# A change to a kernel

A Trainium2 kernel in raw Bass. Each change is traced through the code before it is run; then its result is given, and at the end why.

## The inputs

From the reference program:

~~~python
D_MODEL = 1024
BATCH = 1
SEQ = 512
DEPTH = 1
PLE_DIM = 256
MLA_HEADS = 4
QK_NOPE_DIM = 128
QK_ROPE_DIM = 64
QK_HEAD_DIM = QK_NOPE_DIM + QK_ROPE_DIM
V_HEAD_DIM = 128
Q_LORA_RANK = 256
KV_LORA_RANK = 128
ROPE_THETA = 10000.0
MLA_WIDTH = MLA_HEADS * V_HEAD_DIM
Q_BLOCK = 128
MLSTM_HEADS = 4
MLSTM_HEAD_DIM = 128
MLSTM_WIDTH = MLSTM_HEADS * MLSTM_HEAD_DIM
CONV_WIDTH = 4
CHUNK = 64
D_MIX = MLA_WIDTH + MLSTM_WIDTH
IN_SIZES = (Q_LORA_RANK, KV_LORA_RANK, QK_ROPE_DIM, MLSTM_WIDTH, MLSTM_WIDTH, MLSTM_WIDTH, MLSTM_WIDTH, MLSTM_HEADS, MLSTM_HEADS)
D_IN = sum(IN_SIZES)
D_FF = ((8 * D_MODEL + 3 * 256 - 1) // (3 * 256)) * 256
EPS = 1e-6
DIFF_HEADS = 4
DIFF_HEAD_DIM = 64
DIFF_WIDTH = DIFF_HEADS * 2 * DIFF_HEAD_DIM
FOX_HEADS = 8
FOX_HEAD_DIM = 64
FOX_WIDTH = FOX_HEADS * FOX_HEAD_DIM
MIX_WIDTH = DIFF_WIDTH + FOX_WIDTH
IN_COLS = 3 * DIFF_WIDTH + 3 * FOX_WIDTH + FOX_HEADS
D_FF_2 = 4 * D_MODEL
N_BUCKETS = 32
MAX_DISTANCE = 128
NEG = -1e30
def setup_inputs(seed=0):
    out = dict(first_inputs(seed))
    for name, value in second_inputs(seed + 1).items():
        if name != "x":
            out[name + "_2"] = value
    return out
def setup_inputs(seed=0):
    import zlib
    import numpy as np
    out = dict(_drawn_inputs(seed))
    spreads = {}
    factors = {'q_norm': 4.841,
     'kv_norm': 2.756,
     'conv_b': 14.835,
     'gate_bias_i': 200.0,
     'b_f_2': 48.032,
     'lam_q1_2': 200.0,
     'lam_k1_2': 4.229,
     'lam_q2_2': 120.336,
     'lam_k2_2': 21.592,
     'subln_g_2': 2.743,
     'mlstm_norm': 5.226}
    for name, (base, spread) in spreads.items():
        noise = np.random.default_rng([zlib.crc32(name.encode()), seed]).standard_normal(out[name].shape)
        drawn = base * np.exp(spread * noise) if base else spread * noise
        out[name] = __import__('jax').numpy.asarray(drawn.astype(out[name].dtype))
    for name, factor in factors.items():
        out[name] = (out[name] * factor).astype(out[name].dtype)
    return out
~~~

## The kernel

This version passes the check below. Parts that the changes do not touch are left out, as marked.

~~~python
import math
from contextlib import ExitStack
import numpy as np
import concourse.bass as bass
from concourse import mybir
F32 = mybir.dt.float32
F32R = mybir.dt.float32r
I32 = mybir.dt.int32
ALU = mybir.AluOpType
ACT = mybir.ActivationFunctionType
AXIS_X = mybir.AxisListType.X
P = 128
# ... lines 13 to 15 left out
KD = D // P
EPS = 1e-6
NEG = -1e30
Q_RANK, KV_RANK, ROPE, NOPE, MLA_V, MLA_H = 256, 128, 64, 128, 128, 4
ML_H, ML_D, ML_W, TAPS = 4, 128, 512, 4
FF1 = 2816
KF1 = FF1 // P
PLE = 256
C_KV, C_ROPE = Q_RANK, Q_RANK + KV_RANK
C_MQ = C_ROPE + ROPE
C_MK, C_MV, C_MO, C_MI = (C_MQ + n * ML_W for n in (1, 2, 3, 4))
C_MF = C_MI + ML_H
MLA_SCALE = float(np.float32((NOPE + ROPE) ** -0.5))
ML_SCALE = float(np.float32(ML_D ** -0.5))
# ... lines 30 to 37 left out
BUCKETS, MAX_DISTANCE = 32, 128
BIAS_W = 2 * P
DOWN = 2.0 ** -32
CLAMP = 2.0 ** 58
OVERFLOWS = 2.0 ** 28.5
SMALLEST = 2.0 ** -50
# ... lines 44 to 52 stand in the diff
          ("up_0_rest", HALF2 - 4), ("down_0", 2 * KD), ("up_1", HALF2), ("down_1", 2 * KD)]
GROUP = 4
SLAB0, NSLABS = {}, 0
for _name, _n in PHASES:
    SLAB0[_name] = NSLABS
    NSLABS += _n
SLAB0["glu"], SLAB0["up_0"] = SLAB0["glu_rest"] - GROUP, SLAB0["up_0_rest"] - GROUP
OUT1 = [SLAB0["out1"] + n for n in range(KD)]
# ... lines 61 to 63 left out
def out_slot(slabs, m):
    return slabs[m] % 2
def used_by(slabs, m):
    return slabs[m] + 1
# ... lines 68 to 81 left out
for _n, (_name, _t, _a) in enumerate(NORMS):
# ... lines 83 to 99 left out
H0 = {"attn_post": 0, "attn_post_b": KD, "ffn_post": 2 * KD, "ple": 3 * KD, "post_2": 4 * KD, "post_2_b": 5 * KD, "mlp_post_2": 6 * KD}
U0 = [0, KD, 3 * KD, 4 * KD, 5 * KD]
SPLITS = ([f"mv{t}" for t in range(ST)] + ["kpe0", "kpe1"] + CONV[0:2] + ["cq0", "cq1", "ckv"] + CONV[2:]
          + ["qpe0"] + [f"v{t}" for t in range(ST)] + ["kn0", "qn0", "kn1", "qn1", "qpe1", "kn2", "kn3", "qn2", "qn3"] + ["p0", "p1"]
          + ["dq0", "dk0"] + [f"bias{h}" for h in range(4)] + [f"dv{t}" for t in range(ST)]
          + ["dq1", "dk1", "dq2", "dk2", "dq3", "dk3", "fq0", "fk0", "fq1", "fk1"]
          + ["ncum"] + [f"fv{t}" for t in range(ST)] + ["fq2", "fk2", "fq3", "fk3"])
SPLIT_NO = {name: n for n, name in enumerate(SPLITS)}
# ... lines 108 to 116 left out
            return a, v
        v -= HEADS[a] * ST
def halves(key, *steps):
    return {step: (key, n * KD // 2, (n + 1) * KD // 2) for n, step in enumerate(steps)}
def quarters(key, first):
# ... lines 122 to 128 stand in the diff
                  for key in EXPANDED}
EXPANSION_BLOCK = {"qpe0": 0, "qpe1": 2, "v0": 4, "v1": 4, "v2": 4, "v3": 4, "kn0": 0, "kn1": 1, "kn2": 2, "kn3": 3, "qn0": 4, "qn1": 6,
# ... lines 131 to 146 stand in the diff
    f = FILLS[a].get(step)
    return f[0] if f and f[1] == 0 else None
def fill_ended(a, step):
    f = FILLS[a].get(step)
    return f[0] if f and f[2] == (KD // 2 if f[0][:2] == "oa" else KD) else None
PROJECTED = ["dq0", "dk0", "dq1", "dk1", "dq2", "dk2", "dq3", "dk3", "fq0", "fk0", "fq1", "fk1", "fq2", "fk2", "fq3", "fk3"]
# ... lines 153 to 189 left out
    return slice(j * HALF, (j + 1) * HALF)
def operand_tiles(key):
    h = int(key[2])
    return (df_tiles(h) if key[0] == "d" else FX_TILES[h])[key[1]]
def low_tiles(key):
# ... lines 195 to 201 stand in the diff
def at(n, it, per):
    return it * per + n
def at_head(a, step, lag):
    first = 0
    for other in PASSES[a] if a in PASSES else PASSES["first"]:
# ... lines 207 to 213 left out
def plan_psum(sem):
    uses, freed = {}, {}
    def use(key, bank, full, free, turns=1, step=0):
        uses[key] = (bank, freed.get(bank), full)
        freed[bank] = (free[0], free[1] + (turns - 1) * step)
    def slab(name, n=0):
        return (sem.slab_used, SLAB0[name] + n + 1)
# ... lines 221 to 224 left out
        use(("stat", name), bank_of, (sem.stat_ready, n + 1), (sem.root_done, n + 1))
        use(("spread", name), bank_of, (sem.spread_ready, n + 1), (used, value))
    def fill(key):
        own = SECOND_FILL_BANK if key in SECOND_FILLS else STAT_BANK
        if key[:2] == "oa":
# ... lines 230 to 235 stand in the diff
            n = EXPANDED.index(key)
            filled = slab(EXPANSION_SLAB[key]) if key in LAST_EXPANSION else (sem.expanded, sum(k not in LAST_EXPANSION for k in EXPANDED[:n + 1]))
            use(key, own, filled, (sem.rope_read, 2 + int(key[3])) if key[:3] == "qpe" else split(key))
        elif key == "mlstat":
            use(("stat", "ml"), STAT_BANK, (sem.stat_ready, NORM_NO["ml"] + 1), (sem.ml_mean, 1))
        elif key[:6] == "mlnorm":
            h = int(key[6])
            filled = (sem.spread_ready, NORM_NO["ml"] + 1) if h == ML_H - 1 else (sem.ml_spread, h + 1)
            use(("spread", f"ml{h}"), own, filled, (sem.head_normed, h + 1))
        else:
            use(key, own, slab(key), (sem.projected, PROJECTED.index(key) + 1))
    def attention(g):
        for step in range(units_of(g) + LAG_TAIL[g]):
            if fill_begun(g, step) and fill_begun(g, step) not in SECOND_FILLS:
# ... lines 250 to 264 left out
    def second_fills(g):
        for step in range(units_of(g) + LAG_TAIL[g]):
            if fill_begun(g, step) in SECOND_FILLS:
                fill(fill_begun(g, step))
    for t in range(ST):
        use(f"mv{t}", t, slab("mv", 3), split(f"mv{t}"))
    stat("attn_pre", sem.rstd_copied, 1)
    use("rg", 4, slab("rg"), (sem.rope_read, 1))
    use("lambda", 6, (sem.lambda_ready, 1), (sem.lambda_exp, 1))
    for n, name in enumerate(("cq0", "cq1", "ckv")):
        use(name, (5, 6, 0)[n], slab(name), (sem.rank_copied, n + 1))
    for n, name in enumerate(DENSE):
# ... lines 277 to 279 left out
        taken = (sem.gate_in, int(name[2]) + 1) if name[1] == "o" else (sem.conv_in, CONV.index(name) + 1)
        use(name, (1, 2, 3, 5, 6, 0, 1, 2, 3, 0, 6, 5)[n], slab(name), taken)
# ... lines 282 to 285 left out
    for m in range(KD - 2):
        use(("out1", m, 0), 1 + m % 2, (sem.slab_used, used_by(OUT1, m)), (sem.out_copied, m + 1))
    for m in (KD - 2, KD - 1):
        use(("out1", m, 0), 1 + m % 2, (sem.part_done, m - KD + 3), (sem.out_copied, m + 1))
    for m in (KD - 2, KD - 1):
        use(("out1", m, 1), 4 + m % 2, (sem.slab_used, used_by(OUT1, m)), (sem.out_copied, m + 3))
# ... lines 292 to 300 left out
    for i in range(4):
        use(("glu", i), (5, 6, 2, 3)[i], (sem.slab_used, SLAB0["glu"] + i + 1), glu_free(i), KF1 // 2, 2)
    for i in range(2):
        use(("down1", i), i, (sem.slab_used, SLAB0["down1"] + 3 * i + 3), (sem.out_copied, KD + 2 + i + 1), 4, 2)
    stat("ffn_post", sem.y_scaled, Y0["ffn_post"] + KD)
    for n in range(KD):
        use(f"proj{n}", (2, 3, 4, 5, 6, 0, 1, 2)[n], (sem.slab_used, SLAB0["proj"] + n // 4 + 1), (sem.proj_done, n + 1))
    for m in range(KD):
        use(("ple", m), (3, 4, 5, 6, 0, 1, 3, 4)[m], (sem.slab_used, SLAB0["ple"] + max(GROUP, m + 1)), (sem.ple_sigmoid, m + 1))
    stat("pre_2", sem.rstd_copied, 3)
    for n, name in enumerate(("dq0", "dk0", "dq1")):
        use(name, (5, 6, 4)[n], slab(name), (sem.projected, n + 1))
    for t in range(ST):
        use(f"dv{t}", t, slab("dv", 3), split(f"dv{t}"))
# ... lines 315 to 317 left out
    for t in range(ST):
        use(f"fv{t}", (2, 6, 3, 4)[t], slab("fv", 3), split(f"fv{t}"))
# ... lines 320 to 352 left out
class Semaphores:
    def __init__(self, new):
        self.slab_hi = new("slab_hi")
        self.slab_lo = new("slab_lo")
# ... lines 357 to 394 left out
        self.out_gate = new("out_gate")
        self.gate_in = new("gate_in")
# ... lines 397 to 468 left out
def build(nc, xT, pT_in, pos_in, cols_in, square_in, onehot_in, relb_in, stream, out):
    scratch = nc.dram_tensor("bias_rows", [DF_H, S], F32, kind="Internal").ap()
    decay_rows = nc.dram_tensor("decay_rows", [ML_H, S], F32, kind="Internal").ap()
    with ExitStack() as ctx:
        def sb(name, shape, dt):
            return ctx.enter_context(nc.sbuf_tensor(name, shape, dt))
# ... lines 475 to 511 left out
        sem = Semaphores(lambda name: ctx.enter_context(nc.semaphore(name)))
# ... lines 513 to 521 left out
        def full(eng, key, it=0, step=0):
# ... lines 523 to 579 left out
        def _(sp):
# ... lines 581 to 596 left out
            def twice(h):
                sp.wait_ge(sem.operand_lo, SPLIT_NO[f"dk{h}"] + 1)
                for j in range(2):
                    own, other = head_rows(j), head_rows(1 - j)
                    for tile in (df_tiles(h)["k"][j], df_tiles(h)["low"][j]):
                        sp.dma_start(arena[other, tile].bitcast(F32), arena[own, tile].bitcast(F32)).then_inc(key_twice[h], 16)
            def fox_query(p):
                sp.wait_ge(sem.operand_hi, SPLIT_NO[f"fq{p}"] + 1)
                for j in range(2):
                    own = head_rows(j)
                    sp.dma_start(arena[own, FX_TILES[p]["one"][j]].bitcast(F32), arena[own, FX_TILES[p]["q"][j]].bitcast(F32)).then_inc(fox_query_set[p], 16)
            def fox_key(p):
                sp.wait_ge(sem.operand_hi, SPLIT_NO[f"fk{p}"] + 1)
                for j in range(2):
                    own, other = head_rows(j), head_rows(1 - j)
                    sp.dma_start(arena[other, FX_TILES[p]["k"][j]].bitcast(F32), arena[own, FX_TILES[p]["k"][j]].bitcast(F32)).then_inc(fox_key_set[p], 16)
# ... lines 613 to 659 left out
        def _(pool):
# ... lines 661 to 688 left out
            for h in GATE_TANH.values():
                pool.wait_ge(sem.out_tanh, h - 1)
                nc.gpsimd.tensor_scalar(t(MO + h), t(MO + h), 1.0, 0.5, ALU.add, ALU.mult).then_inc(sem.out_gate, 1)
            pool.wait_ge(sem.hidden_scaled, KF1)
# ... lines 693 to 713 left out
        def _(pe):
# ... lines 715 to 723 left out
            def slab(n, slot, blk, width=P):
                return [w[:, slot, blk * P:blk * P + width] for w in (w_hi, w_lo)]
# ... lines 726 to 1022 left out
            def out1(m, c, part_, between=None):
# ... lines 1024 to 1026 left out
                for k in range(KD // 2 if begun else KD):
# ... lines 1028 to 1030 left out
                    last = three(o[:, part_], slab(0, out_slot(OUT1, m), k), pair(MIX_HI + k, MIX_LO + k, cols_=part_), k == 0 and not begun, k == last_k)
# ... lines 1032 to 1039 left out
            for m in range(KD - 2):
                out1(m, 0, slice(0, S)).then_inc(sem.slab_used, 1)
            for m in (KD - 2, KD - 1):
                out1(m, 0, EARLY).then_inc(sem.part_done, 1)
            out1(KD - 2, 1, LATE, at_place(3, stat, "attn_post")).then_inc(sem.slab_used, 1)
            out1(KD - 1, 1, LATE, at_place(0, spread, "attn_post")).then_inc(sem.slab_used, 1)
# ... lines 1046 to 1053 left out
            def glu(it):
                for i in range(4):
# ... lines 1056 to 1059 left out
                    for k in range(KD):
                        last = three(o[:, :], slab(0, slot, k), u(k), k == 0, k == KD - 1)
# ... lines 1062 to 1068 left out
            with pe.Fori(3, KF1 // 2) as it:
                glu(it)
            def down1(it):
                for i in range(2):
                    o = None
                    for n in range(3):
                        slot = arrived("down1", 3 * i + n, it, 6)
                        if n == 0:
                            key = ("down1", i)
# ... lines 1078 to 1080 left out
                        for k in range(SLAB * n, min(SLAB * n + SLAB, KF1)):
                            if first_turn(it) and i == 0:
                                pe.wait_ge(sem.hidden_lo, k + 1)
                            last = three(o[:, :], slab(0, slot, k % SLAB), pair(k, KF1 + k), k == 0, k == KF1 - 1)
                        last.then_inc(sem.slab_used, 1)
            down1(0)
            with pe.Fori(1, KD // 2) as it:
                down1(it)
            pe.wait_ge(sem.operand_lo, SPLIT_NO["p1"] + 1)
            for n in range(2):
                slot = arrived("proj", n)
                for m in range(4):
                    last = features(f"proj{4 * n + m}", slot, 2 * m, [u(6), u(7)])
# ... lines 1094 to 1098 left out
            group([("ple", m) for m in range(GROUP)], "ple", 2)
            for m in range(GROUP, KD):
                features(("ple", m), arrived("ple", m), 0, [gate_u(k) for k in range(KD)]).then_inc(sem.slab_used, 1)
            def first_projection(key, fresh, places):
                slot, o = arrived(key), claim(key)
                for k in range(KD):
                    if fresh:
                        u_ready(3, k)
                    last = three(o[:, :], slab(0, slot, k), u(k), k == 0, k == KD - 1)
# ... lines 1108 to 1115 left out
            def df_score(n, h, i):
# ... lines 1117 to 1123 left out
                for j in range(2):
                    o = claim(("score", "df", n, j))
                    queries = arena[:, df_tiles(h)["q"][j], i * P:w]
                    pe.matmul(o[:, 0:w], queries, arena[:, df_tiles(h)["k"][j], 0:w], start=True, stop=False)
                    pe.matmul(o[:, 0:w], queries, arena[:, df_tiles(h)["low"][j], 0:w], start=False, stop=False)
# ... lines 1129 to 1138 left out
            for n in range(KD // 2):
                slot = arrived("fv", n)
                for k in (2 * n, 2 * n + 1):
                    for i in range(ST):
                        o = claim(f"fv{i}") if k == 0 else bank[uses[f"fv{i}"][0]]
                        x = [part_[:, k, i * P:(i + 1) * P] for part_ in (u_hi, u_lo)]
                        last = three(o[:, :], x, slab(0, slot, (k % 2) * ST, S), k == 0, k == KD - 1)
# ... lines 1146 to 1150 left out
            def fx_score(n, h, i):
# ... lines 1152 to 1160 left out
                for queries, keys in (("q", "k"), ("one", "low")):
                    pe.matmul(o[:, 0:w], arena[:, FX_TILES[p][queries][j], i * P:w], arena[:, FX_TILES[p][keys][j], 0:w],
                              start=queries == "q", stop=False)
                pe.matmul(o[:, i * P:w], ident_r, mask_r, start=False, stop=True).then_inc(sem.score_ready, 1)
            attention("fx", {"fx": fx_score}, {"fx": lambda h, j: [fx_values(j)[:, h * P + n * FX_D:h * P + (n + 1) * FX_D] for n in range(2)]}, fx_fill)
            def ob(m, c, part_, between=None):
# ... lines 1167 to 1169 left out
                for k in range(KD // 2):
                    if (m, c) == (0, 0):
                        pe.wait_ge(sem.mix_lo, FX_SPLIT[2 * k + 1] + 1)
                    last = three(o[:, part_], slab(0, out_slot(OUT2B, m // 2), m % 2 * (KD // 2) + k), pair(MIX_HI + 4 + k, MIX_LO + 4 + k, cols_=part_), k == 0, k == KD // 2 - 1)
# ... lines 1174 to 1192 left out
            for half in range(2):
                first_loop = 0 if half else GROUP // 2
                peeled = 1 if half else 3 * GROUP // 2
                def up(it, half=half, first_loop=first_loop):
                    for i in range(2):
# ... lines 1198 to 1203 left out
                        for k in range(KD):
                            last = three(o[:, :], slab(0, slot, k), u(k), k == 0, k == KD - 1)
# ... lines 1206 to 1214 left out
                def down(it, tiles_=range(2), half=half):
                    for i in tiles_:
                        o = None
                        for n in range(2):
# ... lines 1219 to 1225 left out
                            for k in range(SLAB * n, SLAB * n + SLAB):
                                if first_turn(it) and i == 0:
                                    pe.wait_ge(sem.hidden_lo, KF1 + half * HALF2 + k + 1)
                                last = three(o[:, :], slab(0, slot, k % SLAB), pair(k, HALF2 + k), k == 0, k == HALF2 - 1)
# ... lines 1230 to 1235 left out
            for c, part_ in enumerate(PARTS):
                o = claim(("last", c))
                for k in range(HALF2):
# ... lines 1239 to 1241 left out
                    last = three(o[:, part_], slab(0, slot, k % SLAB), pair(k, HALF2 + k, cols_=part_), k == 0, k == HALF2 - 1)
# ... lines 1243 to 1257 left out
        def _(act):
            def slab_hi(s, it=0, step=0):
                s += 1
                if isinstance(it, int) and at(s, it, step) >= NSLABS:
                    return
                act.wait_ge(slab_loaded[s % 2], at((s // 2 + 1) * 16, it, step // 2 * 16))
                if s >= 2:
                    act.wait_ge(sem.slab_used, at(s - 1, it, step))
                nc.scalar.activation(w_hi[:, s % 2], raw[:, s % 2], ACT.Copy).then_inc(sem.slab_hi, 1)
            def out_hi(slabs, m):
                slab_hi(slabs[m] - 1)
# ... lines 1269 to 1273 left out
            def stacked_hi(name, pair_, src, scale=1.0):
                for j in range(2):
                    own = head_rows(j)
                    ins = nc.scalar.activation(arena[own, pair_[j]], src[own, :], ACT.Copy, scale=scale)
                ins.then_inc(sem.operand_hi, 1)
            def root(name, width, eps="eps"):
                i = token_tiles(name)
                own = slice(i[0], i[-1] + 1)
                o = full(act, ("stat", name))
                sums = o[:, i[0] * P::P] if name == "mlp_post_2_b" else o[:, own]
                nc.scalar.activation(roots[:, RSTD0[name], own], sums, ACT.Sqrt, scale=1.0 / width, bias=col(eps)).then_inc(sem.root_done, 1)
# ... lines 1285 to 1309 left out
            def pre_hi_by_parts(r, name, norm, gain, between, begun=0):
                for c, part_ in enumerate(PARTS):
# ... lines 1312 to 1401 left out
            slab_hi(SLAB0[DENSE[0]])
            rank_square(2)
            def convolved(n):
                h, keys = n // 2, n % 2
                acc = conv_tile(n)
                act.wait_ge(sem.conv_done, n + 1)
                nc.scalar.activation(acc, acc, ACT.Silu).then_inc(sem.conv_silu, 1)
                act.wait_ge(sem.conv_silu, n + 1)
                operand_hi(CONV[n], ar((KH if keys else QH) + h), acc, ML_SCALE if keys else 1.0)
            def out_gates(*heads):
                for h in heads:
# ... lines 1413 to 1420 stand in the diff
                if name[1] == "o":
                    continue
                if name == "mq2":
                    out_gates(0, 1)
                n = CONV.index(name)
# ... lines 1426 to 1439 left out
                if n == 2:
                    for k, name in enumerate(("cq0", "cq1", "ckv")):
# ... lines 1442 to 1476 left out
            def first_head(step):
                if step in ROTARY_SPLIT:
                    n = ROTARY_SPLIT[step]
                    act.wait_ge(sem.rope_added, 2 + n)
                    stacked_hi(f"qpe{n}", A_QPE[2 * n:2 * n + 2], t(TMP), MLA_SCALE)
                if step in GATE_TANH:
                    h = GATE_TANH[step]
                    act.wait_ge(sem.gate_in, h + 1)
# ... lines 1485 to 1491 left out
            def first_convert(step):
                if step in FIRST_CONVERT:
                    slab_hi(SLAB0[FIRST_CONVERT[step]])
# ... lines 1495 to 1497 left out
            def copy_and_square(name, norm, slabs, it):
                for i in range(2):
                    for n in range(slabs):
                        slab_hi(SLAB0[name] + slabs * i + n, it, 2 * slabs)
                    o = full(act, (name, i), it, 2 * slabs)
# ... lines 1503 to 1508 left out
            def out1(m, c, part_):
                o = full(act, ("out1", m, c))
# ... lines 1511 to 1514 left out
            for m in range(KD - 2):
                out_hi(OUT1, m + 2)
                out1(m, 0, slice(0, S))
                if m + 1 < GROUP:
                    aside_hi(FIRST["glu"][m + 1])
            for m in (KD - 2, KD - 1):
                out1(m, 0, EARLY)
            root("attn_post", D)
            out1(KD - 2, 1, LATE)
            part_hi("attn_post", "ffn_pre_norm", 0, 0)
            out1(KD - 1, 1, LATE)
# ... lines 1526 to 1551 left out
            with act.Fori(3, KF1 // 2) as it:
                glu(it)
            nc.scalar.activation(root_table[:, :], col("one"), ACT.Sqrt)
            copy_and_square("down1", "ffn_post", 3, 0)
# ... lines 1556 to 1558 left out
            with act.Fori(1, KD // 2) as it:
                copy_and_square("down1", "ffn_post", 3, it)
            slab_hi(SLAB0["proj"])
# ... lines 1562 to 1565 left out
            def keep_projection(*tiles_):
                for n in tiles_:
                    act.wait_ge(sem.y_scaled, Y0["ffn_post"] + n + 1)
                    nc.scalar.activation(t(n), full(act, f"proj{n}")[:, :], ACT.Copy).then_inc(sem.proj_done, 1)
            gate_hi(0)
            slab_hi(SLAB0["proj"] + 1)
# ... lines 1572 to 1575 left out
            slab_hi(SLAB0["ple"])
# ... lines 1577 to 1579 left out
            slab_hi(SLAB0["ple"] + 1)
# ... lines 1581 to 1584 left out
            slab_hi(SLAB0["ple"] + 2)
            gate_hi(7)
            slab_hi(SLAB0["ple"] + 3)
            def next_hi(k):
                act.wait_ge(sem.h_done, H0["ple"] + k + 1)
                nc.scalar.activation(u_hi[:, k], h_sb[:, k], ACT.Copy, scale=col("ln_attn_pre_2", k)).then_inc(sem.u_hi, 1)
                nc.scalar.activation(t(k), h_sb[:, k], ACT.Square).then_inc(sem.sq_done, 1)
            def gate(m):
                o = full(act, ("ple", m))
                if m >= 2:
                    act.wait_ge(sem.h_done, H0["ple"] + m - 1)
# ... lines 1596 to 1598 left out
            slab_hi(SLAB0["ple"] + 4)
# ... lines 1600 to 1603 left out
            slab_hi(SLAB0["ple"] + 5)
# ... lines 1605 to 1607 left out
            slab_hi(SLAB0["ple"] + 6)
# ... lines 1609 to 1611 left out
            slab_hi(SLAB0["ple"] + 7)
# ... lines 1613 to 1674 left out
            def fx_head(step):
                h = at_head("fx", step, LAG_HEAD["fx"])
                if h == FX_H - 1:
                    own = fx_split_rows(h)
                    nc.scalar.activation(arena[own, MIX_HI + 4 + h // 2], full(act, ("ctx", "fx", h))[head_rows(0), :], ACT.Copy).then_inc(sem.mix_hi, 1)
# ... lines 1680 to 1683 left out
                if h in FX_SPLIT:
                    own = fx_split_rows(h)
                    act.wait_ge(sem.ctx_summed, h + 1)
                    nc.scalar.activation(arena[own, MIX_HI + 4 + h // 2], tiles[own, MO + h // 2], ACT.Copy).then_inc(sem.mix_hi, 1)
# ... lines 1688 to 1727 left out
            for half in range(2):
                first = KF1 + half * HALF2
# ... lines 1730 to 1762 left out
            for c, (name, part_) in enumerate((("mlp_post_2", EARLY), ("mlp_post_2_b", LATE))):
# ... lines 1764 to 1771 left out
        def _(dve):
# ... lines 1773 to 1785 left out
            def slab_lo(s, it=0, step=0):
                s += 1
                if isinstance(it, int) and at(s, it, step) >= NSLABS:
                    return
                dve.wait_ge(sem.slab_hi, at(s + 1, it, step))
                low(w_lo[:, s % 2], raw[:, s % 2], w_hi[:, s % 2]).then_inc(sem.slab_lo, 1)
            def out_lo(slabs, m):
                slab_lo(slabs[m] - 1)
# ... lines 1794 to 1799 left out
            def stacked_lo(name, hi, lo, src, scale, swap):
                dve.wait_ge(sem.operand_hi, SPLIT_NO[name] + 1)
                for j in range(2):
                    own = head_rows(j)
                    ins = low(arena[head_rows(1 - j) if swap else own, lo[j]], src[own, :], arena[own, hi[j]], scale)
# ... lines 1805 to 1828 left out
            def inverse_root(name):
                n = RSTD0[name]
                dve.wait_ge(sem.root_done, NORM_NO[name] + 1)
                if name not in ("ml", "df"):
                    i = token_tiles(name)
                    own = slice(i[0], i[-1] + 1)
                    nc.vector.reciprocal(rstds[:, n, own], roots[:, n, own]).then_inc(sem.rstd_done, 1)
# ... lines 1836 to 1879 left out
            def post_norm_by_parts(name, gain, r, pre_gain, between):
                for c, part_ in enumerate(PARTS):
                    own = name + "_b" * c
                    factor = rstd(own)
# ... lines 1884 to 1887 left out
                    def scaled(k):
                        if k >= 2:
                            dve.wait_ge(sem.h_done, H0[own] + k - 1)
                        stt(tiles[:, TMP + k % 2, part_], tiles[:, k, part_], col(gain, k), factor[:, part_], ALU.mult, ALU.mult).then_inc(sem.y_scaled, 1)
                    def added(k):
                        dve.wait_ge(sem.y_scaled, Y0[own] + k + 1)
# ... lines 1894 to 1981 left out
            def rotary_angles():
# ... lines 1983 to 1994 left out
                bound = float(np.float32(3.1415925))
# ... lines 1996 to 2049 left out
            slab_lo(SLAB0[DENSE[0]])
# ... lines 2051 to 2053 left out
            def convolved(n):
                h, keys = n // 2, n % 2
                dve.wait_ge(sem.conv_silu, n + 1)
                operand_lo(CONV[n], ar((KL if keys else QL) + h), conv_tile(n), ar((KH if keys else QH) + h), ML_SCALE if keys else 1.0)
# ... lines 2058 to 2062 left out
                stt(early[:, RANK_RAW[2]], early[:, RANK_RAW[2]], col("kv_norm"), factor[:, :], ALU.mult, ALU.mult).then_inc(sem.rank_scaled, 1)
            def out_gate(h):
                tt(t(MO + h), full(dve, f"mo{h}")[:, :], t(RSTD), ALU.mult).then_inc(sem.gate_in, 1)
            def near_bias():
                dve.wait_ge(sem.bias_row, 1)
                nc.vector.tensor_scalar(bias_rows[:, 0:BIAS_W], bias_rows[:, 0:BIAS_W], bias_rows[:, S - 1:S], None, ALU.subtract)
# ... lines 2069 to 2079 stand in the diff
                acc, o = conv_tile(n), conv_input(n)
                z = full(dve, CONV[n])
                if n >= 2:
                    dve.wait_ge(sem.conv_done, n - 1)
                tt(o, z[:, :], t(RSTD), ALU.mult).then_inc(sem.conv_in, 1)
                slab_lo(SLAB0[name] + 1)
# ... lines 2086 to 2094 left out
                if n:
                    convolved(n - 1)
                if n == 7:
                    convolved(7)
                if n == 1:
                    ranks_scaled()
# ... lines 2101 to 2106 stand in the diff
                if not swapped:
                    dve.wait_ge(sem.operand_lo, SPLIT_NO["qpe0" if n else "kpe1"] + 1)
                tt(t(TMP + swapped), full(dve, key)[:, :], early[:, SIN if swapped else COS], ALU.mult).then_inc(sem.rope_read, 1)
                if swapped:
# ... lines 2111 to 2117 stand in the diff
                    stt(every, full(dve, ("stat", "ml"))[:, 0:ML_H * ST], 1.0 / ML_D, guard, ALU.mult, ALU.add).then_inc(sem.ml_mean, 1)
                    inverse_root("ml")
                elif key[:6] == "mlnorm":
                    ml_normed(int(key[6]))
            def first_split(key):
                if key[0] == "v":
# ... lines 2124 to 2161 left out
            def first_contexts(step):
                h = at_head("ml", step, LAG_HEAD["ml"])
                if h is not None:
                    dve.wait_ge(sem.sq_done, SQ0["ml"] + h + 1)
                    dve.wait_ge(sem.out_gate, h + 1)
# ... lines 2167 to 2169 left out
            def first_head(step):
                if step == ML_STAT - 3:
                    ml_guard()
                if step - 1 in ROTARY_SPLIT:
                    n = ROTARY_SPLIT[step - 1]
                    both = A_QPE[2 * n:2 * n + 2]
                    stacked_lo(f"qpe{n}", both, both, t(TMP), MLA_SCALE, swap=True)
# ... lines 2177 to 2182 left out
            def first_convert(step):
                if step - 1 in FIRST_CONVERT:
                    slab_lo(SLAB0[FIRST_CONVERT[step - 1]])
# ... lines 2186 to 2189 left out
            def sum_squares(name, norm, slabs, it):
                for i in range(2):
                    for n in range(slabs):
                        slab_lo(SLAB0[name] + slabs * i + n, it, 2 * slabs)
# ... lines 2194 to 2218 left out
            def glu(it):
                for i in range(4):
# ... lines 2221 to 2233 left out
                    else:
# ... lines 2235 to 2238 left out
                        hidden(m, m, KF1, 0, it)
# ... lines 2240 to 2243 left out
            with dve.Fori(3, KF1 // 2) as it:
                glu(it)
            clear_sum("ffn_post")
            sum_squares("down1", "ffn_post", 3, 0)
            for k in range(2):
                operand_lo(f"p{k}", u_lo[:, 6 + k], t(TMP + k), u_hi[:, 6 + k])
            with dve.Fori(1, KD // 2 - 1) as it:
                sum_squares("down1", "ffn_post", 3, it)
            sum_squares("down1", "ffn_post", 3, KD // 2 - 1)
            slab_lo(SLAB0["proj"])
            inverse_root("ffn_post")
            def then_ple(k):
                if k == 1:
                    slab_lo(SLAB0["proj"] + 1)
                dve.wait_ge(sem.u_hi, U0[2] + k + 1)
                low(arena[:, KD + k], h_sb[:, k], arena[:, k]).then_inc(sem.u_lo, 1)
                if k in (2, 4, 6, 7):
                    slab_lo(SLAB0["ple"] + k // 2 - (k < KD - 1))
# ... lines 2262 to 2265 left out
            def ple(m):
# ... lines 2267 to 2271 left out
            ple(0)
            slab_lo(SLAB0["ple"] + 4)
            ple(1)
            next_lo(0)
            ple(2)
            next_lo(1)
            slab_lo(SLAB0["ple"] + 5)
            ple(3)
            next_lo(2)
            ple(4)
            next_lo(3)
            slab_lo(SLAB0["ple"] + 6)
            ple(5)
# ... lines 2285 to 2287 left out
            slab_lo(SLAB0["ple"] + 7)
            ple(6)
            add_all("pre_2", 2, 3)
            next_lo(6)
            ple(7)
# ... lines 2293 to 2305 left out
            def projected_lo(key):
                scale = {"dq": DF_SCALE, "fq": FX_SCALE}.get(key[:2], 1.0)
                queries = key[1] == "q"
                stacked_lo(key, operand_tiles(key), operand_tiles(key) if queries else low_tiles(key), t(TMP), scale, swap=queries)
# ... lines 2310 to 2384 left out
            def fx_head(step):
                h = at_head("fx", step, LAG_HEAD["fx"])
                if h is not None:
                    o, own, p = full(dve, ("ctx", "fx", h)), head_rows(h % 2), h // 2
                    if h == FX_H - 1:
                        mix_low(FX_SPLIT[h], own, 4 + p, o[head_rows(0), :])
                    else:
                        dve.wait_ge(sem.ctx_taken, h + 1)
                        tt(tiles[own, MO + p], tiles[own, MO + p], o[own, :], ALU.add).then_inc(sem.ctx_summed, 1)
                h = at_head("fx", step - 2, LAG_HEAD["fx"])
                if h in FX_SPLIT:
                    own, p = fx_split_rows(h), h // 2
                    mix_low(FX_SPLIT[h], own, 4 + p, tiles[own, MO + p])
# ... lines 2398 to 2445 left out
            for half in range(2):
                first = KF1 + half * HALF2
# ... lines 2448 to 2494 left out
            for c, (name, part_) in enumerate((("mlp_post_2", EARLY), ("mlp_post_2_b", LATE))):
# ... lines 2496 to 2505 left out
def blocks(w, rows, columns):
    return np.concatenate([w[r * P:(r + 1) * P, c] for r in rows for c in columns], axis=1)
# ... lines 2508 to 2513 left out
def each_tile(w, c, width):
    return [slab for n in range(c, c + width, P) for slab in by_feature(w, slice(n, n + P))]
def pack(i):
    w = i["w_in"]
    zeros = np.zeros((D, P), np.float32)
# ... lines 2519 to 2522 left out
    swap = np.r_[ROPE // 2:ROPE, 0:ROPE // 2]
    slabs = by_token(w, C_MV) + by_feature(gates1, slice(0, P)) + each_tile(w, 0, Q_RANK + KV_RANK)
    for name in DENSE:
        slabs += each_tile(w, {"q": C_MQ, "k": C_MK, "o": C_MO}[name[1]] + int(name[2]) * P, P)
    uq, ukv, head, head_kv = i["w_uq"], i["w_ukv"], NOPE + ROPE, NOPE + MLA_V
    def rotary(n):
        return [blocks(uq, range(2), [np.concatenate([h * head + NOPE + order for h in (2 * n, 2 * n + 1)])]) for order in (np.arange(ROPE), swap)]
    def queries(h):
# ... lines 2531 to 2537 stand in the diff
    set_aside = list(first)
    for w in gate_up[GROUP:]:
        slabs += by_feature(w, slice(0, P))
    slabs += each_tile(i["w_down"], 0, D)
    for c in (0, D // 2):
        slabs.append(np.concatenate([blocks(i["w_ple_proj"], range(2), [slice(n, n + P)]) for n in range(c, c + D // 2, P)], axis=1))
    slabs += by_group(i["w_ple_gate"]) + each_tile(i["w_ple_gate"], GROUP * P, D - GROUP * P)
    w = i["w_in_2"]
    for h in range(4):
        slabs += each_tile(w, h * P, P) + each_tile(w, W2 + h * P, P)
        if h == 0:
            slabs += by_token(w, 2 * W2)
    gates2[:, 0:FX_H] = w[:, 6 * W2:6 * W2 + FX_H]
    fox = [each_tile(w, 3 * W2 + h * P, P) + each_tile(w, 4 * W2 + h * P, P) for h in range(4)]
    slabs += fox[0] + by_feature(gates2, slice(0, P)) + fox[1] + by_token(w, 5 * W2) + fox[2] + fox[3]
    o = [np.concatenate([blocks(i["w_out_2"], range(4 * half, 4 * half + 4), [slice(n * P, (n + 1) * P)]) for n in (m, m + 1)], axis=1)
         for half in range(2) for m in range(0, KD, 2)]
    first = by_group(i["w_up_2"])
    slabs += o
    set_aside += first
    for half in range(2):
        first = GROUP * P if half == 0 else FF2 // 2
        slabs += each_tile(i["w_up_2"], first, (half + 1) * FF2 // 2 - first)
        slabs += each_tile(i["w_down_2"][half * FF2 // 2:(half + 1) * FF2 // 2], 0, D)
    stream = np.zeros((NSLABS + NASIDE, P, SLAB * P), np.float32)
    assert len(slabs) == NSLABS and len(set_aside) == NASIDE
    for n, s in enumerate(slabs + set_aside):
        stream[n, :, :s.shape[1]] = s
    return stream
def columns(i):
    c = np.zeros((P, NCOLS), np.float32)
    def put(name, v):
        v = np.ascontiguousarray(v).reshape(-1, P).T
# ... lines 2571 to 2578 left out
    for n, name in enumerate(("lam_q1_2", "lam_q2_2", "lam_k1_2", "lam_k2_2")):
# ... lines 2580 to 2583 left out
    n = np.arange(P) % (ROPE // 2)
    c[:, COLS["inv_freq"]] = np.float32(10000.0) ** (-(2 * n).astype(np.float32) / np.float32(ROPE))
    c[:, COLS["sign"]] = np.where(np.arange(P) % ROPE < ROPE // 2, -1.0, 1.0)
# ... lines 2587 to 2590 left out
def bucket_of(dist):
    exact = BUCKETS // 2
    d = np.maximum(dist, 1).astype(np.float32)
    large = exact + (np.log(d / np.float32(exact)) / np.float32(math.log(MAX_DISTANCE / exact)) * np.float32(BUCKETS - exact))
    return np.where(dist < exact, dist, np.minimum(large.astype(np.int32), BUCKETS - 1))
def kernel(**inputs):
# ... lines 2597 to 2599 left out
    for name, a in inputs.items():
        a = np.asarray(a)
        i[name.removesuffix("_2") + "_2" if name.endswith("_2") else name] = a[0] if name not in ("rel_bias_2",) else a
    far = np.arange(S)[None, :]
    dist = BIAS_W - 1 - far
    onehot = ((bucket_of(np.maximum(dist, 0)) == np.arange(BUCKETS)[:, None]) & (dist >= 0)).astype(np.float32)
    onehot[BUCKETS - 1, S - 1] = 1.0
    square = np.zeros((P, 3, P), np.float32)
    square[:, 0] = np.eye(P, dtype=np.float32)
    square[:, 1] = np.triu(np.full((P, P), NEG, np.float32), 1)
    square[:, 2] = square[::-1, 0]
    arrays = {
        "xT": np.ascontiguousarray(i["x"].T), "pT": np.ascontiguousarray(i["p"][0].T), "positions": i["positions"],
        "columns": columns(i), "square": square, "onehot": onehot, "rel_bias": np.ascontiguousarray(i["rel_bias_2"]), "stream": pack(i),
# ... lines 2614 to 2619 left out
    return np.ascontiguousarray(r.results[0]["out_hT"].T)[None]
~~~

## The check

Each version is built for the chip and then run in the instruction-level simulator with its race detector on. The run must end, and the outputs must be finite and agree with the reference within bounds. A version can fail by a data race, a semaphore race, a deadlock, NaN or inf, wrong values, a read of memory that it has not written, or a refusal by the build. The simulator fills memory that was never written with NaN and refuses most reads of bytes that still belong to an earlier tile. The race detector takes semaphore waits and drains, with what follows from them, as order. Queue order serves between TensorE's matmuls and transposes, except in the row-tile case below; on another engine it does not order a compute instruction's write after an earlier compute instruction's read, whatever the distance. It also counts as data races, when nothing orders them, two engines on one PSUM bank and 32-partition quadrant, reads included; two matmuls from different row tiles of one tiling mode into one bank and quadrant; and two Pool instructions in which different Q7 cores both read or both write the same 16 partitions, the cores being counted from each operand's start partition. A wait on an engine's compute instruction covers its earlier compute instructions. Most reads of SBUF or PSUM bytes last written under another tensor's name are refused, padding included.

## Change 1, to the kernel above

~~~diff
--- before.py
+++ after.py
@@ -44,9 +44,9 @@
 WARM = 4
 SLAB = 8
 CONV = [f"m{c}{h}" for h in range(ML_H) for c in "qk"]
-DENSE = [f"m{c}{h}" for h in range(ML_H) for c in "qko"[:2 + (h < 2)]] + ["mo2", "mo3"]
+DENSE = [f"m{c}{h}" for h in range(ML_H) for c in "qko"[:2 + (h < 2)]] + ["mo2"]
 PHASES = [("mv", 4), ("rg", 1), ("cq0", 1), ("cq1", 1), ("ckv", 1)] + [(key, 1) for key in DENSE] + [
-          ("exp0", 1), ("exp1", 1), ("exp2", 1), ("out1", KD), ("glu_rest", 2 * KF1 - 4), ("down1", 3 * KD), ("proj", 2), ("ple", KD),
+          ("mo3", 1), ("exp0", 1), ("exp1", 1), ("exp2", 1), ("out1", KD), ("glu_rest", 2 * KF1 - 4), ("down1", 3 * KD), ("proj", 2), ("ple", KD),
           ("dq0", 1), ("dk0", 1), ("dv", 4), ("dq1", 1), ("dk1", 1), ("dq2", 1), ("dk2", 1), ("dq3", 1), ("dk3", 1),
           ("fq0", 1), ("fk0", 1), ("gates2", 1), ("fq1", 1), ("fk1", 1), ("fv", 4),
           ("fq2", 1), ("fk2", 1), ("fq3", 1), ("fk3", 1), ("out2a", KD // 2), ("out2b", KD // 2),
@@ -122,7 +122,7 @@
     return {first + n: (key, 2 * n, 2 * n + 2) for n in range(4)}
 def eighth(m, step):
     return {step + n: (f"oa{m}", 2 * n, 2 * n + 2) for n in range(2)}
-EXPANSIONS = {0: "qpe0", 1: "qpe1", 3: "v0", 5: "v1", 7: "v2", 8: "v3", 10: "kn0", 11: "qn0", 13: "kn1", 14: "qn1",
+EXPANSIONS = {4: "qpe0", 5: "qpe1", 6: "v0", 7: "v1", 8: "v2", 9: "v3", 11: "kn0", 12: "qn0", 13: "kn1", 14: "qn1",
               16: "qpe2", 17: "qpe3", 19: "kn2", 20: "kn3", 21: "qn2", 23: "qn3"}
 EXPANDED = list(EXPANSIONS.values())
 EXPANSION_SLAB = {key: ("exp0", "exp1", "exp2")[(key in ("kn0", "kn1", "kn2", "kn3", "qn0", "qn1")) + 2 * (key in ("qpe2", "qpe3", "qn2", "qn3"))]
@@ -131,16 +131,18 @@
                    "qpe2": 0, "qpe3": 2, "qn2": 4, "qn3": 6}
 LAST_EXPANSION = ("v3", "kn3", "qn3")
 ML_STAT, ML_SPREAD = 24, 26
-GATE_TANH = {4: 2, 10: 3}
+LAST_GATE_AT = (0, 1, 2, 3)
+GATE_TANH = {4: 2, 9: 3}
 FILLS = {"first": ({step: (key, 0, KD) for step, key in EXPANSIONS.items()}
+                   | {step: ("mo3", 2 * n, 2 * n + 2) for n, step in enumerate(LAST_GATE_AT)}
                    | {ML_STAT: ("mlstat", 0, KD)} | {ML_SPREAD + h: (f"mlnorm{h}", 0, KD) for h in range(ML_H)}
                    | {32: ("out1_0", 4, 6), 33: ("out1_0", 6, 8), 34: ("out1_1", 4, 6), 35: ("out1_1", 6, 8)}),
          "df": (halves("dk1", 0, 1) | halves("dq2", 2, 3) | halves("dk2", 4, 5) | halves("dq3", 6, 7) | halves("dk3", 8, 9)
                 | halves("fq0", 10, 11) | halves("fk0", 12, 13) | halves("gates2", 14, 15) | halves("fq1", 16, 17) | halves("fk1", 18, 19)),
          "fx": (quarters("fq2", 0) | quarters("fk2", 4) | quarters("fq3", 8) | quarters("fk3", 12)
                 | eighth(0, 16) | eighth(1, 18) | eighth(2, 20) | eighth(3, 23) | eighth(4, 25) | eighth(5, 28) | eighth(6, 31) | eighth(7, 34))}
-FIRST_CONVERT = {5: "exp0", 10: "exp1", 22: "exp2"}
-ROTARY_SPLIT = {3: 0, 19: 1}
+FIRST_CONVERT = {6: "exp0", 10: "exp1", 22: "exp2"}
+ROTARY_SPLIT = {7: 0, 19: 1}
 SECOND_OUT = 24
 ASIDE_HI, ASIDE_LO = 34, 35
 def fill_begun(a, step):
@@ -195,7 +197,7 @@
     h = int(key[2])
     return (df_tiles(h) if key[0] == "d" else FX_TILES[h])["low"]
 PROB, MO, TMP, SSUM, SQ, RSTD, NTILES = 0, 4, 8, 10, 11, 13, 14
-SECOND_FILL_BANK, SECOND_FILLS = 6, ("qpe1", "v1", "v3", "qn0", "qn1", "qpe3", "kn3", "qn3", "mlnorm0", "mlnorm2", "fk2", "fk3", "oa1", "oa3", "oa5", "oa7")
+SECOND_FILL_BANK, SECOND_FILLS = 6, ("qpe0", "v0", "v2", "qn0", "qn1", "qpe3", "kn3", "qn3", "mlnorm0", "mlnorm2", "fk2", "fk3", "oa1", "oa3", "oa5", "oa7")
 PT_BANKS, STAT_BANK = {"ml": (3, 4), "mla": (3, 4), "df": (3, 4), "fx": (2, 3, 4)}, 7
 SCORE_BANKS = {"ml": (2, 0, 1), "mla": (0, 1, 2), "df": (0, 1, 2, 6), "fx": (0, 1)}
 CTX_BANKS = {"ml": (5,), "mla": (5,), "df": (5,), "fx": (5,)}
@@ -230,6 +232,8 @@
             m = int(key[2])
             filled = (sem.slab_used, SLAB0["out2a"] + m // 2 + 1) if m % 2 else (sem.part_ready, m // 2 + 1)
             use(key, own, filled, (sem.part_kept, m + 1))
+        elif key == "mo3":
+            use(key, own, slab(key), (sem.gate_in, ML_H))
         elif key == "gates2":
             use(key, STAT_BANK, slab(key), (sem.forget_in, 1))
         elif key in EXPANDED:
@@ -1413,8 +1417,7 @@
                     act.wait_ge(sem.gate_in, h + 1)
                     nc.scalar.activation(t(MO + h), t(MO + h), ACT.Sigmoid).then_inc(sem.out_gate, 1)
             for i, name in enumerate(DENSE):
-                if i < len(DENSE) - 1:
-                    slab_hi(SLAB0[name] + 1)
+                slab_hi(SLAB0[name] + 1)
                 if i == 0:
                     root("cq", Q_RANK)
                     root("ckv", KV_RANK)
@@ -2069,11 +2072,8 @@
                 nc.vector.memset(bias_rows[:, BIAS_W:S - 1], NEG).then_inc(sem.bias_near, 1)
             for i, name in enumerate(DENSE):
                 if name[1] == "o":
-                    if name == "mo3":
-                        near_bias()
                     out_gate(int(name[2]))
-                    if i < len(DENSE) - 1:
-                        slab_lo(SLAB0[name] + 1)
+                    slab_lo(SLAB0[name] + 1)
                     continue
                 n = CONV.index(name)
                 h = n % 2 * ML_H + n // 2
@@ -2101,6 +2101,7 @@
                 elif n == 2:
                     for k, name in enumerate(("cq0", "cq1", "ckv")):
                         operand_lo(name, ar(RANK_LOW[k]), early[:, RANK_RAW[k]], ar(RANK[k]))
+            near_bias()
             dve.wait_ge(sem.gate_cols_done, 1)
             def qpe_taken(key):
                 n, swapped = divmod(int(key[3]), 2)
@@ -2111,7 +2112,9 @@
                     dve.wait_ge(sem.rope_read, 3 + 2 * n)
                     tt(t(TMP), t(TMP), t(TMP + 1), ALU.add).then_inc(sem.rope_added, 1)
             def first_taken(key):
-                if key[:3] == "qpe":
+                if key == "mo3":
+                    out_gate(ML_H - 1)
+                elif key[:3] == "qpe":
                     qpe_taken(key)
                 elif key == "mlstat":
                     every = rstds[:, RSTD0["ml"]:RSTD0["ml"] + ML_H].rearrange("p h n -> p (h n)")
@@ -2531,7 +2534,8 @@
         return blocks(uq, range(2), [slice(h * head, h * head + NOPE)])
     values = [ukv[:, h * head_kv + NOPE:(h + 1) * head_kv] for h in range(MLA_H)]
     keys = [ukv[:, h * head_kv:h * head_kv + NOPE] for h in range(MLA_H)]
-    slabs += [np.concatenate(x, axis=1) for x in (rotary(0) + values, keys + [queries(0), queries(1)], rotary(1) + [queries(2), queries(3)])]
+    expansions = [np.concatenate(x, axis=1) for x in (rotary(0) + values, keys + [queries(0), queries(1)], rotary(1) + [queries(2), queries(3)])]
+    slabs += each_tile(w, C_MO + 3 * P, P) + expansions
     gate_up = [w[:, n:n + P] for n in range(0, FF1, P) for w in (i["w_gate"], i["w_up"])]
     o, first = each_tile(i["w_out"], 0, D), by_group(np.concatenate(gate_up[:GROUP], axis=1))
     slabs += o
~~~

### Trace

1. The diff, hunk by hunk.
- `DENSE` loses "mo3" (12 names to 11). `PHASES` puts slab "mo3" between mo2 and exp0.
- `EXPANSIONS` gets new steps for its first ten keys.
- `LAST_GATE_AT`, `GATE_TANH`, `FILLS["first"]`, `FIRST_CONVERT` and `ROTARY_SPLIT` change. mo3 becomes four quarter fills at steps 0 to 3.
- `SECOND_FILLS`: qpe0, v0, v2 go to bank 6; qpe1, v1 return to bank 7, with v3.
- `plan_psum.fill` gains a mo3 branch with `sem.gate_in`.
- ScalarE and VectorE convert the next slab on every DENSE trip. `near_bias()` moves behind the loop. `first_taken` calls `out_gate(ML_H - 1)`.
- `pack` puts the mo3 columns before the three expansions.

2. Slab order and packing. `PHASES` now reads ..., mo2, mo3, exp0, exp1, exp2, out1, the same total and physical order as before. `pack` writes `each_tile(w, C_MO + 3 * P, P) + expansions` after the DENSE loop, while printed `w = i["w_in"]` still holds; the intervening expansion lines use `uq` and `ukv`. Both operands of the `+` are lists. With D = 1024, a tile of 128 columns is one 8-block slab, so the unseen assertion input is unchanged and `len(slabs) == NSLABS` keeps its count.

3. Conversions. `slab_hi(s)` first does `s += 1`, so trip i of DENSE converts DENSE position i + 2. Trip 9 (mk3) converts mo3, trip 10 (mo2) converts exp0. Before, trip 10 also converted exp0 and trip 11 was guarded. No slab is skipped or repeated: FIRST_CONVERT at 6 names exp0 and converts exp1, 10 converts exp2, 22 converts the first out1. VectorE follows one step later with the same names.

4. Does a conversion wait on something behind it? Let mo3 have number q. exp0 is q+1 and waits `slab_used >= q`, thus mo2 used. exp1 is q+2 and waits q+1, thus mo3 finished at PE step 3; ScalarE asks at step 6. exp2 waits q+2, thus exp0 finished with v3, now at PE step 9; ScalarE asks at step 10. kn0 needs exp1 at PE step 11, with VectorE's part at step 7. qpe2 needs exp2 at 16, with VectorE's part at 11. These rows run forward.

5. Gate counts. `out_gate` adds one to `gate_in` for mo0, mo1, mo2, then mo3: 1, 2, 3, 4. The plan frees the mo3 bank at `(sem.gate_in, ML_H)` = 4, which agrees. `fill_begun` gives mo3 at step 0 (f[1] = 0), and `fill_ended` at step 3 (f[2] = 8 = KD). ScalarE's step 9 waits `h + 1` = 4. Pool waits `out_tanh >= h - 1` = 2 for head 3; its order over {2, 3} is kept. The result lands in `t(MO + 3)`, and VectorE's context code waits `out_gate >= 4` before head 3. The chain closes.

6. The read operands of the moved gate. `tt(t(MO + h), full(dve, "mo3"), t(RSTD), mult)` takes one PSUM input and one SBUF input, which VectorE may do. Could RSTD have been replaced by then? Printed `rstd_copied` counts are 1 for attn_pre and 3 for pre_2, with the one between not printed; inside the first attention the statistic is mlstat, written to `rstds`, not tile 13. No printed line replaces it by step 3.

7. Does the activation survive to step 3? The u_hi/u_lo allocation is left out. The printed later writes, `u_hi[:, k]` in `next_hi` and `u_lo[:, 6 + k]` for p0/p1, are long after. The early attention operands that are printed go to `arena` (A_QPE). No clobber is visible.

8. PSUM banks. DENSE banks by index end with mk3 in 0, mo2 in 6; bank 5 was mo3's and is left by mq1, so ctx bank 5 inherits an earlier free. mo3 holds bank 7 for steps 0 to 3. qpe0 opens bank 6 at step 4 after mo2's `gate_in` 3; qpe1 opens bank 7 at 5 after `gate_in` 4. ML scores use 2, 0, 1, PT banks 3, 4, ctx 5, so banks 6 and 7 are free of them. Four quarters in bank 7 form one accumulation with no other group in that bank, and the Trainium skill's PSUM page says that a second `first_mm` in the same bank and quadrant would clear its bits.

9. Bank turns. Bank 6: qpe0 4, v0 6, v2 8, qn0 12, qn1 14. Bank 7: mo3 0-3, qpe1 5, v1 7, v3 9, kn0 11, kn1 13. The tightest gap is two steps; bank 7 already has kn2 19 to qn2 21. v0 waits `rope_read` 2 and v1 waits 3, both from `qpe_taken`, whose step lag is left out.

10. Split order is the sharper question. `SPLITS` puts qpe0 before v0. Previously ROTARY_SPLIT was 3 and v0 was filled at 3; now the rotary split is at 7 and v0 at 6. Could v0 split first? Suppose ScalarE takes v0 at 6, so `operand_hi` reaches qpe0's count through v0. VectorE's v0 split normally waits for `SPLIT_NO["v0"] + 1`, two counts past kpe/cq, which includes the qpe0 split. If VectorE runs that first, it already waited for both before `stacked_lo("qpe0")` at step 8. If it runs after, the order is the listed one. The exact split lag is left out; under the first of these two orders, the qpe0 read is covered.

11. Does swapped order release a bank too soon? v2 at PE step 8 waits v0's low count, which needs both v0 and qpe0 low parts; VectorE does the latter at step 8. That is late rather than early. A cycle would need VectorE's step-8 head to wait on PE work after the v2 fill. The loop bodies are left out, so the printed lines show no such cycle, but this margin is thinner than before.

12. TMP. `qpe_taken("qpe0")` writes t(TMP) after kpe1's low split. ScalarE reads it at 7 after `rope_added` 2, VectorE at 8, and qpe2 at step 16 waits qpe0's low count. If v0 went ahead, v2's fill waits v0's low count, which needs both low parts, and VectorE's v2 split follows that fill before the reuse.

13. `near_bias()` follows mo2's trip instead of standing inside mo3's trip. Its own wait on `bias_row` 1 and its inc of `bias_near` go with it. The tensor_scalar covers columns 0 to 255 and the memset 256 to 510; column S-1 remains. Nothing new overlaps.

14. The PE dispatcher for first-attention fills is left out and has no hunk. It must accept "mo3" with k ranges; FILLS carries ranges for every entry and out1_0 is already filled in pieces there. Nothing printed decides it.

15. Weighing. No printed line gives a fault. The riskiest new access is the qpe0/v0 exchange in split and bank order, covered by the counts `SPLIT_NO["v0"] + 1` and `rope_read` 2. Remaining risk: a step-8 wait cycle and the unseen PE fill. Forecast: passes, with a deadlock the likeliest alternative.

Verdict before the run: it passes the check (chance of passing: 66 in 100).

### Result

The version passed the check. It also gave the right result on a Trainium2 chip.

## Why change 1 passed

A near version deadlocked:

~~~text
DeadlockException: Deadlock detected!
simulate(): machine quiescent with 19 timeline(s) still parked — deadlock:
  core 0 I-10571: parked on SemWait { wait: SyncWait { sync_type: semaphore, id: 101, ant_name: Some("slab_lo"), wait_mode: sem_ge_reg, wait_value: None, wait_reg: Some("SP_tmp_71") }, receive_overhead_ns: 0 }
  core 0 I-1300: parked on SemWait { wait: SyncWait { sync_type: semaphore, id: 156, ant_name: Some("ml_kept"), wait_mode: sem_ge_imm, wait_value: Some(3), wait_reg: None }, receive_overhead_ns: 12 }
[cut]
~~~

From that version to this one:

~~~diff
--- before.py
+++ after.py
@@ -2073,6 +2073,4 @@
             for i, name in enumerate(DENSE):
                 if name[1] == "o":
-                    if name == "mo3":
-                        near_bias()
                     out_gate(int(name[2]))
                     slab_lo(SLAB0[name] + 1)
@@ -2104,4 +2102,5 @@
                     for k, name in enumerate(("cq0", "cq1", "ckv")):
                         operand_lo(name, ar(RANK_LOW[k]), early[:, RANK_RAW[k]], ar(RANK[k]))
+            near_bias()
             dve.wait_ge(sem.gate_cols_done, 1)
             def qpe_taken(key):
~~~

The easiest place to break is the call that raises `bias_near`. `near_bias()` used to stand under `if name == "mo3":` inside `for i, name in enumerate(DENSE):`, and the change takes "mo3" out of `DENSE`. Left there, the branch is never true, no instruction of `near_bias` is emitted, and `.then_inc(sem.bias_near, 1)` goes with it. The new call after the loop, before `dve.wait_ge(sem.gate_cols_done, 1)`, emits it exactly once.

The near version differs only in that call. It ends with 19 timelines parked, among them a `slab_lo` wait whose register is named `SP_tmp_71` and an `ml_kept` wait for 3. The part of the message shown does not name `bias_near`, and the lines that wait on it are left out. Likely such a waiter stops first and the slab loads and attention work stall behind it.

The moved gate itself closes: `first_taken` calls `out_gate(ML_H - 1)`, the fourth increment of `gate_in`, matching the plan's `(sem.gate_in, ML_H)` and ScalarE's `h + 1` for head 3.

The deciding rule comes from the code: a wait needs its increment to be emitted. The result was also right on the chip; the near version on a chip is not run.

The trace in hindsight. The forecast was right. Step 13 came nearest: it saw `near_bias()` moved with its wait and its inc of `bias_near`, but not that the old branch becomes unreachable, and step 15 ranked the qpe0/v0 exchange as riskiest instead.

False: step 1, "new steps for its first ten keys": kn1 stays at 13 and qn1 at 14, so eight keys move. Step 10, "two counts past kpe/cq": `SPLIT_NO["v0"] + 1` is 19, two past the last CONV split (17) and eight past ckv (11).

Steps 9, 10, 11 and 14 rested on left-out lags, split bodies or the PE fill dispatcher. The pass settles step 11's cycle and step 14's fill for the simulator.

To carry over. When a name is removed from a list that a loop walks, look in that loop for branches on that name and check that each increment they emitted is still emitted once elsewhere.
